# Attention masks seeded into PSUM by ScalarE instead of added by an identity matmul, in both attention layers

A Trainium2 kernel in raw Bass, reviewed for correctness before it was run.

## The reference

~~~python
import math
import jax, jax.numpy as jnp
from jax import lax
import numpy as np
D_MODEL = 2048
BATCH = 1
SEQ = 256
DEPTH = 2
N_MIXERS = 2
N_HEADS = 16
HEAD_DIM = D_MODEL // N_HEADS
DSA_KV_HEADS = 4
DSA_GROUP = N_HEADS // DSA_KV_HEADS
IDX_HEADS = 16
IDX_DIM = 128
TOPK_MAX = 256
Q_BLOCK = 128
D_FF = 5632
CONV_WIDTH = 3
ROPE_THETA = 10000.0
NORM_EPS = 1e-6
N_A_LAYERS = (DEPTH + 1) // 2
N_B_LAYERS = DEPTH // 2
DSA_Q_COLS = N_HEADS * HEAD_DIM
DSA_KV_COLS = DSA_KV_HEADS * HEAD_DIM
DSA_QI_COLS = IDX_HEADS * IDX_DIM
DSA_KI_COLS = IDX_DIM
DSA_WI_COLS = IDX_HEADS
DSA_IN_COLS = DSA_Q_COLS + 2 * DSA_KV_COLS + DSA_QI_COLS + DSA_KI_COLS + DSA_WI_COLS
kernel_name = "hybrid_stickbreaking_dsa_convffn"
def _rmsnorm(x, g):
    xf = x.astype(jnp.float32)
    y = xf * lax.rsqrt(jnp.mean(xf * xf, axis=-1, keepdims=True) + NORM_EPS)
    return (y * g.astype(jnp.float32)).astype(x.dtype)
def _rope_tables(seq_len, dim):
    inv_freq = 1.0 / (ROPE_THETA ** (jnp.arange(0, dim, 2, dtype=jnp.float32) / dim))
    ang = jnp.arange(seq_len, dtype=jnp.float32)[:, None] * inv_freq[None, :]
    return jnp.cos(ang), jnp.sin(ang)
def _rope(x, cos, sin):
    half = x.shape[-1] // 2
    shp = (x.shape[1],) + (1,) * (x.ndim - 3) + (half,)
    c = cos.reshape(shp).astype(x.dtype)
    s = sin.reshape(shp).astype(x.dtype)
    x1, x2 = x[..., :half], x[..., half:]
    return jnp.concatenate([x1 * c - x2 * s, x2 * c + x1 * s], axis=-1)
def _stick_breaking_attention(h, w_qkv, w_o):
    B, S, _ = h.shape
    qkv = (h @ w_qkv).reshape(B, S, 3, N_HEADS, HEAD_DIM)
    q = qkv[:, :, 0].transpose(0, 2, 1, 3)
    k = qkv[:, :, 1].transpose(0, 2, 1, 3)
    v = qkv[:, :, 2].transpose(0, 2, 1, 3)
    nb = S // Q_BLOCK
    q_blocks = q.reshape(B, N_HEADS, nb, Q_BLOCK, HEAD_DIM).transpose(2, 0, 1, 3, 4)
    s_pos = jnp.arange(S)
    scale = 1.0 / math.sqrt(HEAD_DIM)
    def one_block(args):
        qb, bi = args
        t_pos = bi * Q_BLOCK + jnp.arange(Q_BLOCK)
        z = jnp.einsum('bhtd,bhsd->bhts', qb, k).astype(jnp.float32) * scale
        mask = (s_pos[None, :] < t_pos[:, None])[None, None]
        neg_log_1m_beta = jnp.where(mask, jax.nn.softplus(z), 0.0)
        between = lax.cumsum(neg_log_1m_beta, axis=3, reverse=True) - neg_log_1m_beta
        log_a = jax.nn.log_sigmoid(z) - between
        a = jnp.where(mask, jnp.exp(log_a), 0.0)
        return jnp.einsum('bhts,bhsd->bhtd', a.astype(v.dtype), v)
    out = lax.map(one_block, (q_blocks, jnp.arange(nb)))
    out = out.transpose(1, 0, 3, 2, 4).reshape(B, S, N_HEADS * HEAD_DIM)
    return out @ w_o
def _dsa_attention(h, w_in, q_norm_g, k_norm_g, ik_norm_g, w_o):
    B, S, _ = h.shape
    proj = h @ w_in
    o0 = DSA_Q_COLS
    o1 = o0 + DSA_KV_COLS
    o2 = o1 + DSA_KV_COLS
    o3 = o2 + DSA_QI_COLS
    o4 = o3 + DSA_KI_COLS
    q = proj[..., :o0].reshape(B, S, N_HEADS, HEAD_DIM)
    k = proj[..., o0:o1].reshape(B, S, DSA_KV_HEADS, HEAD_DIM)
    v = proj[..., o1:o2].reshape(B, S, DSA_KV_HEADS, HEAD_DIM)
    qi = proj[..., o2:o3].reshape(B, S, IDX_HEADS, IDX_DIM)
    ki = proj[..., o3:o4]
    wi = proj[..., o4:]
    cos, sin = _rope_tables(S, HEAD_DIM)
    q = _rope(_rmsnorm(q, q_norm_g), cos, sin)
    k = _rope(_rmsnorm(k, k_norm_g), cos, sin)
    cos_i, sin_i = _rope_tables(S, IDX_DIM)
    qi = _rope(qi, cos_i, sin_i)
    ki = _rope(_rmsnorm(ki, ik_norm_g), cos_i, sin_i)
    topk = min(TOPK_MAX, S // 4)
    nb = S // Q_BLOCK
    q_b = q.reshape(B, nb, Q_BLOCK, N_HEADS, HEAD_DIM).swapaxes(0, 1)
    qi_b = qi.reshape(B, nb, Q_BLOCK, IDX_HEADS, IDX_DIM).swapaxes(0, 1)
    wi_b = wi.reshape(B, nb, Q_BLOCK, IDX_HEADS).swapaxes(0, 1)
    s_pos = jnp.arange(S)
    b_idx = jnp.arange(B)[:, None, None]
    idx_scale = 1.0 / math.sqrt(IDX_DIM)
    head_w_scale = 1.0 / math.sqrt(IDX_HEADS)
    attn_scale = 1.0 / math.sqrt(HEAD_DIM)
    def one_block(args):
        qb, qib, wib, bi = args
        t_pos = bi * Q_BLOCK + jnp.arange(Q_BLOCK)
        logits = jnp.einsum('bthe,bse->bths', qib, ki).astype(jnp.float32) * idx_scale
        score = jnp.einsum('bths,bth->bts', jax.nn.relu(logits),
                           wib.astype(jnp.float32)) * head_w_scale
        admissible = (s_pos[None, :] <= t_pos[:, None])[None]
        score = jnp.where(admissible, score, -jnp.inf)
        _, sel = lax.top_k(score, topk)
        k_sel = k[b_idx, sel]
        v_sel = v[b_idx, sel]
        valid = sel <= t_pos[None, :, None]
        qg = qb.reshape(B, Q_BLOCK, DSA_KV_HEADS, DSA_GROUP, HEAD_DIM)
        s = jnp.einsum('btgrd,btkgd->btgrk', qg, k_sel).astype(jnp.float32) * attn_scale
        s = jnp.where(valid[:, :, None, None, :], s, -jnp.inf)
        p = jax.nn.softmax(s, axis=-1)
        o = jnp.einsum('btgrk,btkgd->btgrd', p.astype(v.dtype), v_sel)
        return o.reshape(B, Q_BLOCK, N_HEADS * HEAD_DIM)
    out = lax.map(one_block, (q_b, qi_b, wi_b, jnp.arange(nb)))
    out = out.swapaxes(0, 1).reshape(B, S, N_HEADS * HEAD_DIM)
    return out @ w_o
def _conv_ffn(h, w_up, conv_w, conv_b, w_down):
    u = h @ w_up
    S = u.shape[1]
    up = jnp.pad(u, ((0, 0), (CONV_WIDTH - 1, 0), (0, 0)))
    c = conv_b
    for j in range(CONV_WIDTH):
        c = c + up[:, j:j + S] * conv_w[j]
    gate, val = jnp.split(c, 2, axis=-1)
    return (jax.nn.silu(gate) * val) @ w_down
def setup_inputs(seed: int = 0) -> dict:
    key = jax.random.key(seed)
    ks = jax.random.split(key, 16)
    f32 = jnp.float32
    def nrm(k, shape, fan_in):
        return jax.random.normal(k, shape, f32) * (fan_in ** -0.5)
    def gain(k, shape):
        return 1.0 + 0.02 * jax.random.normal(k, shape, f32)
    return {
        "x": jax.random.normal(ks[0], (BATCH, SEQ, D_MODEL), f32),
        "attn_norm_g": gain(ks[1], (DEPTH, D_MODEL)),
        "ffn_norm_g": gain(ks[2], (DEPTH, D_MODEL)),
        "sb_w_qkv": nrm(ks[3], (N_A_LAYERS, D_MODEL, 3 * N_HEADS * HEAD_DIM), D_MODEL),
        "sb_w_o": nrm(ks[4], (N_A_LAYERS, N_HEADS * HEAD_DIM, D_MODEL), N_HEADS * HEAD_DIM),
        "dsa_w_in": nrm(ks[5], (N_B_LAYERS, D_MODEL, DSA_IN_COLS), D_MODEL),
        "dsa_q_norm_g": gain(ks[6], (N_B_LAYERS, HEAD_DIM)),
        "dsa_k_norm_g": gain(ks[7], (N_B_LAYERS, HEAD_DIM)),
        "dsa_ik_norm_g": gain(ks[8], (N_B_LAYERS, IDX_DIM)),
        "dsa_w_o": nrm(ks[9], (N_B_LAYERS, N_HEADS * HEAD_DIM, D_MODEL), N_HEADS * HEAD_DIM),
        "ffn_w_up": nrm(ks[10], (DEPTH, D_MODEL, 2 * D_FF), D_MODEL),
        "ffn_conv_w": nrm(ks[11], (DEPTH, CONV_WIDTH, 2 * D_FF), CONV_WIDTH),
        "ffn_conv_b": 0.01 * jax.random.normal(ks[12], (DEPTH, 2 * D_FF), f32),
        "ffn_w_down": nrm(ks[13], (DEPTH, D_FF, D_MODEL), D_FF),
    }
def reference(x, attn_norm_g, ffn_norm_g, sb_w_qkv, sb_w_o, dsa_w_in, dsa_q_norm_g,
              dsa_k_norm_g, dsa_ik_norm_g, dsa_w_o, ffn_w_up, ffn_conv_w, ffn_conv_b,
              ffn_w_down):
    for i in range(DEPTH):
        h = _rmsnorm(x, attn_norm_g[i])
        j = i // N_MIXERS
        if i % N_MIXERS == 0:
            mix = _stick_breaking_attention(h, sb_w_qkv[j], sb_w_o[j])
        else:
            mix = _dsa_attention(h, dsa_w_in[j], dsa_q_norm_g[j], dsa_k_norm_g[j],
                                 dsa_ik_norm_g[j], dsa_w_o[j])
        x = x + mix
        h = _rmsnorm(x, ffn_norm_g[i])
        x = x + _conv_ffn(h, ffn_w_up[i], ffn_conv_w[i], ffn_conv_b[i], ffn_w_down[i])
    return x
_drawn_inputs = setup_inputs
def setup_inputs(seed=0):
    import zlib
    import numpy as np
    out = dict(_drawn_inputs(seed))
    spreads = {}
    factors = {'dsa_q_norm_g': 8.0, 'dsa_k_norm_g': 8.0, 'dsa_ik_norm_g': 3.512, 'ffn_conv_b': 3.808}
    for name, (base, spread) in spreads.items():
        noise = np.random.default_rng([zlib.crc32(name.encode()), seed]).standard_normal(out[name].shape)
        drawn = base * np.exp(spread * noise) if base else spread * noise
        out[name] = __import__('jax').numpy.asarray(drawn.astype(out[name].dtype))
    for name, factor in factors.items():
        out[name] = (out[name] * factor).astype(out[name].dtype)
    return out
~~~

## The kernel before

This version passed the check below.

Parts that the change does not touch are left out, as marked.

~~~python
from contextlib import ExitStack
import numpy as np
import concourse.bass as bass
from concourse import mybir
F32 = mybir.dt.float32
F32R = mybir.dt.float32r
ALU = mybir.AluOpType
ACT = mybir.ActivationFunctionType
AX = mybir.AxisListType
P = 128
D = 2048
T = 256
KT = D // P
FF = 5632
FT = FF // P
NH = 16
PAIRS = NH // 2
KVH = 4
TOPK = min(256, T // 4)
TI = TOPK
TOPK_STEPS = 2 * (2 + 2 * (TOPK // 8) - 1 + 8)
EPS = 1e-6
ATT_SCALE = float(P) ** -0.5
WI_SCALE = float(P) ** -0.5 * float(NH) ** -0.5
BIG = 1e30
PIECE = 1024
HALF = PIECE // 2
RING = 4
QKV0 = PAIRS * 12
DUOS = (PAIRS - 2) // 2
L0_LAST = QKV0 - 12
WO = 4 * 8
UPG = FF // 512
UP = UPG * 16
DN = 4 * (FT // 2)
# ... lines 36 to 42 left out
BASE_WO = (QKV0, L1_Q + 4 * PAIRS)
NPIECES = BASE_WO[1] + WO + UP + DN
GROUPS = 4 + 2 * UPG + 4
V_GAIN = 0
V_CONV = 4 * KT
V_DSA = V_CONV + 2 * UPG * 32
NV = V_DSA + 3
C_TRI, C_ONE, C_AVG, C_ID, C_SBM, C_CM, C_COS, C_SIN = 0, 128, 256, 384, 512, 640, 1024, 1280
NC = 1536
ZN = 2 * (T + P)
Z1 = 2 * T
def build(nc, x_in, w_all, vecs_in, consts_in, out):
    with ExitStack() as ctx:
        def sb(name, shape, dt=F32, to=ctx):
            return to.enter_context(nc.sbuf_tensor(name, shape, dt))
        def sem(name):
            return ctx.enter_context(nc.semaphore(name))
        psum = ctx.enter_context(nc.psum_tensor("psum", [P, 8, 512], F32))
# ... lines 61 to 68 left out
        part = sb("part", [P, 4, T])
        upad = sb("upad", [P, 4, 264])
        conv = sb("conv", [P, 4, T])
        gates = sb("gates", [P, 4, T])
        with ExitStack() as mlp:
            hid = sb("hid", [P, FT, 2 * T], F32R, mlp)
        att_ctx = ctx.enter_context(ExitStack())
        att = sb("att", [P, NH, 2 * T], F32R, att_ctx)
        cst = sb("cst", [P, NC], F32, att_ctx)
        idr = sb("idr", [P, P], F32R, att_ctx)
        with ExitStack() as l0:
            sbm_r = sb("sbm_r", [P, P], F32R, l0)
            rsq = sb("rsq", [P, T], F32, l0)
            tq = sb("tq", [P, 2, T], F32, l0)
            tk = sb("tk", [P, 2, T], F32, l0)
            q0 = sb("q0", [P, 2, T], F32, l0)
            k0 = sb("k0", [P, 2, T], F32, l0)
            q_hl = sb("q_hl", [P, 2, 2, T], F32R, l0)
            k_hl = sb("k_hl", [P, 2, 2, T], F32R, l0)
            v_hl = sb("v_hl", [P, 2, 2, 512], F32R, l0)
            sp_hl = sb("sp_hl", [P, 2, ZN], F32R, l0)
# ... lines 90 to 104 left out
        rb = sb("rb", [P, 2, T], F32, l1)
        qr = sb("qr", [P, 2, T], F32, l1)
        rl = sb("rl", [P, 2, 384], F32, l1)
        score = sb("score", [P, 384], F32, l1)
        work = sb("work", [P, 384], F32, l1)
        cum = sb("cum", [P, 384], F32, l1)
        ones = sb("ones", [P, 256], F32, l1)
        top8 = sb("top8", [P, 2, 8], F32, l1)
        tk_n = sb("tk_n", [P, 2, 2], F32, l1)
        selm = sb("selm", [P, 384], F32R, l1)
        cmask2 = sb("cmask2", [P, 384], F32, l1)
        pr = sb("pr", [P, 2, 384], F32, l1)
        prt = sb("prt", [P, 2, 384], F32, l1)
        mx = sb("mx", [P, 2, 2], F32, l1)
        nmx = sb("nmx", [P, 2, 2], F32, l1)
        sums = sb("sums", [P, 2, 2], F32, l1)
        rc = sb("rc", [P, 2, 2], F32, l1)
        rope_c = sb("rope_c", [P, 3, T], F32, l1)
        rope_s = sb("rope_s", [P, 3, T], F32, l1)
# ... lines 124 to 128 left out
        gains_in, vecs_in_s, avg_in, cst_in = sem("gains_loaded"), sem("vecs_loaded"), sem("avg_loaded"), sem("cst_loaded")
        x_loaded = [sem(f"x_loaded{g}") for g in range(4)]
        raw_half, x_half, lo_half, hi_half = sem("raw_half"), sem("x_half"), sem("lo_half"), sem("hi_half")
        stored, pads_zero, ones_set, warm_set = sem("stored"), sem("pads_zero"), sem("ones_set"), sem("warm_set")
        xg_tile, col_done, tail_sum, tail_ready, tail_stored = sem("xg_tile"), sem("col_done"), sem("tail_sum"), sem("tail_ready"), sem("tail_stored")
        acc_free, b_copied = sem("acc_free"), sem("b_copied")
        x_ready, sq_ready, sqsum_ready, fold_ready = sem("x_ready"), sem("sq_ready"), sem("sqsum_ready"), sem("fold_ready")
        xhi_ready, xg_ready = sem("xhi_ready"), sem("xg_ready")
        stat_ready, root_ready, rs_ready = sem("stat_ready"), sem("root_ready"), sem("rs_ready")
        rsq_ready, id_ready = sem("rsq_ready"), sem("id_ready")
        ub_copied, up_scaled, tap0, tap1, tap2 = sem("ub_copied"), sem("up_scaled"), sem("tap0"), sem("tap1"), sem("tap2")
        silu_ready, gated, h_hi, h_ready = sem("silu_ready"), sem("gated"), sem("h_hi"), sem("h_ready")
        up_sum = sem("up_sum")
        qb_copied, kb_copied, q_sum, k_sum = sem("qb_copied"), sem("kb_copied"), sem("q_sum"), sem("k_sum")
        q_scaled, k_scaled, q_hi, k_hi = sem("q_scaled"), sem("k_scaled"), sem("q_hi"), sem("k_hi")
        q_ready, k_ready, v_hi, v_ready = sem("q_ready"), sem("k_ready"), sem("v_hi"), sem("v_ready")
        sp_sum, sp_hi, aw_exp, aw_hi = sem("sp_sum"), sem("sp_hi"), sem("aw_exp"), sem("aw_hi")
        z_ready, az_ready, e_ready, l_ready, sp_ready = (sem(n) for n in ("z_ready", "az_ready", "e_ready", "l_ready", "sp_ready"))
        la_ready, a_ready, o_ready = sem("la_ready"), sem("a_ready"), sem("o_ready")
        att_hi, att_ready = sem("att_hi"), sem("att_ready")
        v1_ready, vcur_ready = sem("v1_ready"), sem("vcur_ready")
        tables_ready = sem("tables_ready")
        wi_copied, wi_sum, wi_turned, rcs_s, wis_ready = (sem(n) for n in ("wi_copied", "wi_sum", "wi_turned", "rcs_s", "wis_ready"))
        rb_copied, rb_sum, rb_u, rb_sq = sem("rb_copied"), sem("rb_sum"), sem("rb_u"), sem("rb_sq")
        ms_ready, ln_ready, rsn_ready = sem("ms_ready"), sem("ln_ready"), sem("rsn_ready")
        terms, roped, qr_ready = sem("terms"), sem("roped"), sem("qr_ready")
        lg_ready, rl_ready, sc_half, sc_ready = sem("lg_ready"), sem("rl_ready"), sem("sc_half"), sem("sc_ready")
        topk_s, early_zero = sem("topk_step"), sem("early_zero")
        s_ready, mx_ready, nm_ready, p_ready, rc_ready, pn_ready = (sem(n) for n in ("s_ready", "mx_ready", "nm_ready", "p_ready", "rc_ready", "pn_ready"))
        tr_ready, pt_ready, av_ready = sem("tr_ready"), sem("pt_ready"), sem("av_ready")
        wg = w_all.rearrange("n p k -> p n k")
        tri, neg_one = cst[:, C_TRI:C_TRI + P], cst[:, C_ONE:C_ONE + P]
        avg_h, ident = cst[:, C_AVG:C_AVG + P], cst[:, C_ID:C_ID + P]
        cmask = cst[:, C_CM:C_CM + 384]
        cos_t, sin_t = cst[:, C_COS:C_COS + T], cst[:, C_SIN:C_SIN + T]
        z_all = psum[:, 5:7, :].rearrange("p b c -> p (b c)")[:, 0:ZN]
        THREE = ((0, 0), (0, 1), (1, 0))
        at, width = (0, 128), (128, 256)
# ... lines 167 to 175 left out
        def _(sp_q):
# ... lines 177 to 187 left out
            with sp_q.Fori(0, loops) as i:
                for s in range(RING):
                    sp_q.wait_ge(lo_ready, i * RING + s + 1)
                    sp_q.dma_start(raw[:, s, :], wg[:, bass.ds(i * RING + RING + s, 1), :]).then_inc(raw_full[s], 16)
            for n in range(RING * (loops + 1), NPIECES):
                sp_q.wait_ge(lo_ready, n - RING + 1)
                sp_q.dma_start(raw[:, n % RING, :], wg[:, n, :]).then_inc(raw_full[n % RING], 16)
            for ct in range(4):
                sp_q.wait_ge(tail_ready, ct + 1)
                sp_q.dma_start(out[:, 12 + ct, :], xres[:, 12 + ct, :]).then_inc(tail_stored, 16)
            sp_q.wait_ge(tail_stored, 64)
        @block.gpsimd
        def _(pool):
            pool.memset(part[:, 0:2, :], 0.0).then_inc(warm_set, 1)
            pool.memset(upad[:, :, 0:2], 0.0).then_inc(pads_zero, 1)
            for g in range(3):
                pool.wait_ge(x_ready, 12 + g + 1)
                pool.dma_start(out[:, 4 * g:4 * g + 4, :], xres[:, 4 * g:4 * g + 4, :]).then_inc(stored, 16)
            pool.wait_ge(stored, 48)
        @block.scalar
        def _(act):
            def split(c, i=None, per=0):
                if c >= NPIECES:
                    return
                act.wait_ge(raw_full[c % RING], times(i, 16 * per // RING) + 16 * (c // RING + 1))
                if c >= RING or i is not None:
                    act.wait_ge(piece_used, times(i, per) + c - RING + 1)
                act.copy(w_hi[:, c % RING, :], raw[:, c % RING, :]).then_inc(hi_ready, 1)
            def norm(m, g):
                if m == 0:
# ... lines 218 to 222 left out
                if m:
                    if g > 1:
                        act.wait_ge(sqsum_ready, 3 * m + g - 1)
                    act.activation(conv[:, :, :] if g else gates[:, :, :], xres[:, 4 * g:4 * g + 4, :], ACT.Square).then_inc(sq_ready, 1)
            def root(m, bank):
                act.wait_ge(stat_ready, m + 1)
                act.activation(rs[:, 0:T + 2], psum[:, bank, 0:T + 2], ACT.Sqrt, bias=eps_ap).then_inc(root_ready, 1)
            def copy_b(group, bank0, last_piece):
                act.wait_ge(piece_used, last_piece + 1)
                if group:
                    act.wait_ge(x_ready, group)
                act.copy(part[:, :, :], psum[:, bank0:bank0 + 4, T:2 * T]).then_inc(b_copied, 1)
            def out_groups(base, per, m, e0=0, tail=None, head=None):
                for g in range(4):
# ... lines 237 to 249 left out
            act.wait_ge(raw_half, 16)
            act.copy(w_hi[:, 0, 0:HALF], raw[:, 0, 0:HALF]).then_inc(hi_half, 1)
            act.wait_ge(gains_in, 16)
            act.wait_ge(x_half, 16)
            for k in range(2):
                act.activation(xg[:, k, 0:T], xres[:, k, :], ACT.Copy, scale=gain(0, k)).then_inc(xhi_ready, 1)
            act.wait_ge(raw_full[0], 16)
            act.copy(w_hi[:, 0, HALF:], raw[:, 0, HALF:]).then_inc(hi_ready, 1)
            act.wait_ge(x_loaded[0], 16)
            for k in range(2, 4):
# ... lines 260 to 265 left out
            def l0_ab(j):
                act.wait_ge(la_ready, j + 1)
                if not isinstance(j, int) or j > 0:
                    act.wait_ge(a_ready, j)
                act.activation(aw[:, :], z_all, ACT.Exp).then_inc(aw_exp, 1)
                act.wait_ge(aw_exp, j + 1)
                if not isinstance(j, int) or j > 0:
                    act.wait_ge(o_ready, j)
                act.copy(aw_hl[:, 0, :], aw[:, :]).then_inc(aw_hi, 1)
            def l0_out(j):
                act.wait_ge(o_ready, j + 1)
                act.copy(att[:, bass.ds(2 * j, 2), 0:T], psum[:, 7, :].rearrange("p (h t) -> p h t", h=2)).then_inc(att_hi, 1)
            def q_copy(j, bank, last_piece):
                act.wait_ge(piece_used, last_piece + 1)
                if not isinstance(j, int) or j > 0:
                    act.wait_ge(q_ready, j)
                act.copy(tq[:, :, :], psum[:, bank:bank + 2, T:2 * T]).then_inc(qb_copied, 1)
            def k_copy(j, bank, last_piece):
                act.wait_ge(piece_used, last_piece + 1)
                if not isinstance(j, int) or j > 0:
                    act.wait_ge(k_ready, j)
                act.copy(tk[:, :, :], psum[:, bank:bank + 2, T:2 * T]).then_inc(kb_copied, 1)
            def q_high(j):
                act.wait_ge(q_scaled, j + 1)
                if not isinstance(j, int) or j > 0:
                    act.wait_ge(z_ready, j)
                act.copy(q_hl[:, :, 0, :], q0[:, :, :]).then_inc(q_hi, 1)
            def k_high(j):
                act.wait_ge(k_scaled, j + 1)
                if not isinstance(j, int) or j > 0:
                    act.wait_ge(z_ready, j)
                act.copy(k_hl[:, :, 0, :], k0[:, :, :]).then_inc(k_hi, 1)
            def softplus(j):
                act.wait_ge(z_ready, j + 1)
                if not isinstance(j, int) or j > 0:
                    act.wait_ge(sp_sum, j)
                act.activation(az[:, :], z_all, ACT.Abs).then_inc(az_ready, 1)
                act.wait_ge(az_ready, j + 1)
                act.activation(az[:, :], az[:, :], ACT.Exp, scale=-1.0).then_inc(e_ready, 1)
                act.wait_ge(e_ready, j + 1)
                act.activation(az[:, :], az[:, :], ACT.Ln, bias=1.0).then_inc(l_ready, 1)
            def softplus_high(j):
                act.wait_ge(sp_sum, j + 1)
                if not isinstance(j, int) or j > 0:
                    act.wait_ge(la_ready, j)
                act.copy(sp_hl[:, 0, :], sp[:, :]).then_inc(sp_hi, 1)
            def v_high(j, last_piece, places):
                act.wait_ge(piece_used, last_piece + 1)
# ... lines 314 to 331 left out
            def l0_first():
                for e in range(12):
                    split(e + RING)
                    if e == 0:
                        act.dma_start(cst[:, :], consts_in[:, 0:NC]).then_inc(cst_in, 16)
                        act.dma_start(vecs[:, V_CONV:NV + 1], vecs_in[:, V_CONV:]).then_inc(vecs_in_s, 16)
                    if e == 1:
                        norm(0, 3)
                    if e in (2, 3):
                        for g in (2 * e - 4, 2 * e - 3):
                            act.activation(early_sq[g], xres[:, 4 * g:4 * g + 4, :], ACT.Square).then_inc(sq_ready, 1)
                    if e == 4:
                        act.wait_ge(cst_in, 16)
                        act.copy(idr[:, :], ident)
                        act.copy(tri_r[:, :], tri)
                        act.copy(neg_r[:, :], neg_one)
                        act.copy(sbm_r[:, :], cst[:, C_SBM:C_SBM + P]).then_inc(id_ready, 1)
                    if e == 6:
                        q_copy(0, 0, 6)
                    if e == 7:
                        k_copy(0, 2, 7)
                    if e == 8:
                        act.wait_ge(vecs_in_s, 16)
                        root(0, 7)
                        act.preload_act_table_set("natural_log_exp_and_others")
                    if e == 9:
# ... lines 358 to 420 left out
            def up_slot(layer, i, e, base):
# ... lines 422 to 424 left out
                if e in (7, 15):
                    act.wait_ge(piece_used, base + 16 * i + e + 1)
                    act.copy(part[:, :, :], psum[:, 4 * val:4 * val + 4, T:2 * T]).then_inc(ub_copied, 1)
                if e in (8, 16):
                    act.wait_ge(up_scaled, u + 1)
# ... lines 430 to 436 left out
                if e == 19:
                    act.wait_ge(gated, f + 1)
                    act.copy(hid[:, bass.ds(4 * i, 4), 0:T], gates[:, :, :]).then_inc(h_hi, 1)
            def mlp_layer(layer):
                base = BASE_WO[layer] + WO
# ... lines 442 to 454 left out
            mlp_layer(0)
            act.dma_start(cst[:, :], consts_in[:, 0:NC]).then_inc(cst_in, 16)
            def evac_index(B, bank0, last_piece):
                act.wait_ge(piece_used, last_piece + 1)
                if not (isinstance(B, int) and B == 0):
                    act.wait_ge(qr_ready, B)
                n = T - TI
                act.copy(tu[:, :, TI:T], psum[:, bank0:bank0 + 2, n:2 * n]).then_inc(rb_copied, 1)
            def evac(B, bank0, nh, last_piece, nb):
                act.wait_ge(piece_used, last_piece + 1)
                act.wait_ge(qr_ready, B)
                act.copy(tu[:, 0:nh, :], psum[:, bank0:bank0 + nh, T:2 * T]).then_inc(rb_copied, 1)
                if nb is not None:
                    act.wait_ge(rb_u, nb + 1)
                    act.activation(usq[:, 0:nh, :], tu[:, 0:nh, :], ACT.Square).then_inc(rb_sq, 1)
            def norm_scale(nh, nb):
                act.wait_ge(ms_ready, nb + 1)
                act.activation(rsn[:, 0:nh, :], psum[:, 5, 0:nh * T].rearrange("p (h t) -> p h t", h=nh), ACT.Ln, bias=eps_ap).then_inc(ln_ready, 1)
                act.wait_ge(ln_ready, nb + 1)
                act.activation(rsn[:, 0:nh, :], rsn[:, 0:nh, :], ACT.Exp, scale=-0.5).then_inc(rsn_ready, 1)
            def relu(t):
                act.wait_ge(lg_ready, t + 1)
                act.wait_ge(sc_ready, t + 1)
                act.activation(rl[:, :, :], psum[:, 6:8, 0:384], ACT.Relu).then_inc(rl_ready, 1)
            def exps(t):
                act.wait_ge(nm_ready, t + 1)
                for h in range(2):
                    for th in range(2):
                        c = slice(at[th], at[th] + width[th])
                        last = act.activation(pr[:, h, c], psum[:, 6 + h, c], ACT.Exp, bias=nmx[:, th, h:h + 1], scale=ATT_SCALE,
                                              accum_out=sums[:, th, h:h + 1])
                last.then_inc(p_ready, 1)
            def prt_copy(t):
                act.wait_ge(tr_ready, t + 1)
                act.copy(prt[:, :, :], psum[:, 6:8, 0:384]).then_inc(pt_ready, 1)
            def out_hi(t):
                act.wait_ge(av_ready, t + 1)
                act.copy(att[:, bass.ds(2 * t, 2), 0:T], psum[:, 4, :].rearrange("p (h t) -> p h t", h=2)).then_inc(att_hi, 1)
            def set_v(g):
                act.copy(v_cur[:, :, :], v_all[:, :, bass.ds(g * P, P)]).then_inc(vcur_ready, 1)
            for e in range(4):
                split(L1_QI0 + e + RING)
                if e == 0:
                    norm(2, 3)
                    act.wait_ge(cst_in, 32)
                    act.copy(idr[:, :], ident).then_inc(id_ready, 1)
            evac_index(0, 0, L1_QI0 + 3)
            for e in range(4):
                split(L1_KI + e + RING)
                if e == 0:
                    root(2, 4)
                    act.preload_act_table_set("natural_log_exp_and_others")
                if e == 1:
                    evac(1, 2, 1, L1_KI + 1, 0)
            act.wait_ge(piece_used, L1_KI + 4)
            act.copy(wi_t[:, :], psum[:, 3, T:2 * T]).then_inc(wi_copied, 1)
            def block1(B, i, per, par, nb, prev_norm, t_relu, t_soft, t_av, base, v_g=None):
                for e in range(4):
                    if e == 0 and v_g is not None:
                        set_v(v_g)
                    if e == 0 and t_soft is not None:
                        exps(t_soft)
                    if e == 0 and t_relu is not None:
                        relu(t_relu)
                    split(base + e + RING, i, per)
                    if e == 1 and prev_norm is not None:
                        norm_scale(prev_norm[1], prev_norm[0])
                    if e == 2 and t_soft is not None:
                        prt_copy(t_soft)
                    if e == 3 and nb is None:
                        evac_index(B, 2 * par, base + times(i, per) + 3)
                    elif e == 3:
                        evac(B, 2 * par, 2, base + times(i, per) + 3, nb)
                    if e == 3:
                        if t_av is not None:
                            out_hi(t_av)
            block1(2, None, 0, 0, None, (0, 1), None, None, None, L1_QI)
            with act.Fori(0, 3) as i:
                block1(3 + 2 * i, i, 8, 1, None, None, 2 * i, None, None, L1_QI + 4)
# ... lines 534 to 536 left out
                    relu(6 + e // 4)
                split(L1_V + e + RING)
            act.wait_ge(piece_used, L1_V + 8)
            for st in range(2):
                last = act.activation(v_all[:, st, :], psum[:, 2 + st, :], ACT.Copy, scale=rs[:, T + st:T + st + 1])
            last.then_inc(v1_ready, 1)
            block1(9, None, 0, 0, 1, None, None, None, None, L1_K)
            block1(10, None, 0, 1, 2, (1, 2), None, None, None, L1_K + 4)
            block1(11, None, 0, 0, 3, (2, 2), None, None, None, L1_Q)
            block1(12, None, 0, 1, 4, (3, 2), None, None, None, L1_Q + 4)
            with act.Fori(0, 3) as i:
                block1(13 + 2 * i, i, 8, 0, 5 + 2 * i, (4 + 2 * i, 2), None, 2 * i, 2 * i, L1_Q + 8, v_g=i)
                block1(14 + 2 * i, i, 8, 1, 6 + 2 * i, (5 + 2 * i, 2), None, 2 * i + 1, 2 * i + 1, L1_Q + 12)
            def l1_head(e):
                if e == 0:
                    set_v(3)
                    exps(6)
                if e == 3:
                    exps(7)
# ... lines 556 to 568 left out
        def _(dve):
# ... lines 570 to 603 left out
            def add_group(o, g, bank0):
                dve.wait_ge(b_copied, o + 1)
                dve.tensor_tensor(part[:, :, :], psum[:, bank0:bank0 + 4, 0:T], part[:, :, :], ALU.add).then_inc(acc_free, 1)
                dve.wait_ge(acc_free, GROUPS * (o // 8) + (4 + 2 * UPG) * (o // 4 % 2) + g + 1)
                dve.tensor_tensor(xres[:, 4 * g:4 * g + 4, :], xres[:, 4 * g:4 * g + 4, :], part[:, :, :], ALU.add).then_inc(x_ready, 1)
            def out_groups(base, per, m, e0=0, tail=None, head=None):
                for g in range(4):
# ... lines 611 to 620 left out
            def add_last():
                for ct in range(4):
                    dve.wait_ge(col_done, ct + 1)
                    dve.tensor_tensor(part[:, ct, :], psum[:, 4 + ct, 0:T], xres[:, 12 + ct, :], ALU.add).then_inc(tail_sum, 1)
                    dve.wait_ge(tail_sum, ct + 1)
                    dve.tensor_tensor(xres[:, 12 + ct, :], psum[:, 4 + ct, T:2 * T], part[:, ct, :], ALU.add).then_inc(tail_ready, 1)
            dve.wait_ge(hi_half, 1)
            dve.tensor_tensor(w_lo[:, 0, 0:HALF], raw[:, 0, 0:HALF], f32(w_hi[:, 0, 0:HALF]), ALU.subtract).then_inc(lo_half, 1)
# ... lines 629 to 645 left out
            def l0_aw_lo(j):
                dve.wait_ge(aw_hi, j + 1)
                dve.tensor_tensor(aw_hl[:, 1, :], aw[:, :], f32(aw_hl[:, 0, :]), ALU.subtract).then_inc(a_ready, 1)
            def over_heads(ap, n=2):
                return ap.unsqueeze(1).to_broadcast([P, n, T])
            def q_add(j, bank):
                dve.wait_ge(qb_copied, j + 1)
                dve.tensor_tensor(tq[:, :, :], psum[:, bank:bank + 2, 0:T], tq[:, :, :], ALU.add).then_inc(q_sum, 1)
            def q_scale(j):
                dve.wait_ge(q_sum, j + 1)
                dve.tensor_tensor(q0[:, :, :], tq[:, :, :], over_heads(rsq[:, :]), ALU.mult).then_inc(q_scaled, 1)
            def q_low(j):
                dve.wait_ge(q_hi, j + 1)
                dve.tensor_tensor(q_hl[:, :, 1, :], q0[:, :, :], f32(q_hl[:, :, 0, :]), ALU.subtract).then_inc(q_ready, 1)
            def k_add(j, bank):
                dve.wait_ge(kb_copied, j + 1)
                dve.tensor_tensor(tk[:, :, :], psum[:, bank:bank + 2, 0:T], tk[:, :, :], ALU.add).then_inc(k_sum, 1)
                dve.wait_ge(k_sum, j + 1)
                dve.tensor_tensor(k0[:, :, :], tk[:, :, :], over_heads(rs[:, 0:T]), ALU.mult).then_inc(k_scaled, 1)
            def k_low(j):
                dve.wait_ge(k_hi, j + 1)
                dve.tensor_tensor(k_hl[:, :, 1, :], k0[:, :, :], f32(k_hl[:, :, 0, :]), ALU.subtract).then_inc(k_ready, 1)
            def softplus_sum(j):
                dve.wait_ge(l_ready, j + 1)
# ... lines 670 to 691 left out
            def l0_first():
                for e in range(12):
# ... lines 694 to 703 left out
                    if e == 8:
                        recip(0)
                        dve.wait_ge(rs_ready, 1)
                        dve.tensor_scalar(rsq[:, :], rs[:, 0:T], ATT_SCALE, None, ALU.mult).then_inc(rsq_ready, 1)
                        dve.wait_ge(rsq_ready, 1)
                        q_scale(0)
# ... lines 710 to 935 left out
            for e in range(4):
# ... lines 937 to 939 left out
                if e == 2:
# ... lines 941 to 946 left out
                    dve.memset(score[:, :], 0.0).then_inc(sc_ready, 1)
                    dve.memset(qr[:, :, 0:TI], 0.0).then_inc(early_zero, 1)
                    dve.memset(ones[:, :], 1.0).then_inc(ones_set, 1)
                    dve.wait_ge(ones_set, 1)
# ... lines 951 to 962 left out
            dve.tensor_tensor(wi_t[:, :], psum[:, 3, 0:T], wi_t[:, :], ALU.add).then_inc(wi_sum, 1)
            def block1(B, i, per, par, nb, prev, t_score, t_soft, t_av, base, extra=None):
                for e in range(4):
                    if e == 0 and t_soft is not None:
# ... lines 967 to 1029 left out
        def _(pe):
            def mm(o, lhsT, rhs, start=False):
                return pe.matmul(o, lhsT, rhs, start=start, stop=True, skip_group_check=True)
            def proj(c, i, per, bank0, act_in, kts, k0_, cols, first, by_tile=False, by_col=False):
                if by_tile:
                    pe.wait_ge(lo_half, 1)
# ... lines 1036 to 1064 left out
            def proj_tokens(c, i, per, places, kts, k0_, cols, first):
# ... lines 1066 to 1076 left out
                last.then_inc(piece_used, 1)
            def stat(m, bank):
                pe.wait_ge(fold_ready, 2 * (m + 1))
                if m == 0:
# ... lines 1081 to 1084 left out
                last.then_inc(stat_ready, 1)
            def settle(bank):
                for n in range(3):
                    mm(psum[:, bank, 0:T], xg[:, 0, 0:P], xg[:, 1, 0:T], True)
# ... lines 1089 to 1095 left out
                        if g == 0:
                            ready(e)
                        final = layer and n0 and g == 3 and e == per - 1
                        proj(base + g * per + e, None, 0, 4 * (g % 2), src, 2, 2 * e, 512, e == 0, by_col=final)
                        if tail and g == 0:
                            tail(e)
            def l0_logits(j):
                pe.wait_ge(q_ready, j + 1)
                pe.wait_ge(k_ready, j + 1)
                if not (isinstance(j, int) and j == 0):
                    pe.wait_ge(a_ready, j)
                for h in range(2):
                    for n, (kp, qp) in enumerate(THREE):
                        new = h == 0 and n == 0
                        mm(psum[:, 5, h * T:(h + 1) * T], k_hl[:, h, kp, 0:P], q_hl[:, h, qp, :], new)
                        mm(psum[:, 6, h * P:(h + 1) * P], k_hl[:, h, kp, P:T], q_hl[:, h, qp, P:T], new)
                mask = sbm_r[:, :].unsqueeze(1).to_broadcast([P, 2, P])
                mm(psum[:, 5, :].rearrange("p (h t) -> p h t", h=2)[:, :, 0:P], idr[:, :], mask)
                mm(psum[:, 6, 0:T].rearrange("p (h t) -> p h t", h=2), idr[:, :], mask).then_inc(z_ready, 1)
            def l0_tri(j):
                pe.wait_ge(sp_ready, j + 1)
                late = psum[:, 5, :].rearrange("p (h t) -> p h t", h=2)[:, :, P:T]
                for part_ in range(2):
                    mm(psum[:, 5, :], tri_r[:, :], sp_hl[:, part_, 0:Z1])
                    mm(late, neg_r[:, :], sp_hl[:, part_, Z1:ZN].rearrange("p (h t) -> p h t", h=2))
                    last = mm(psum[:, 6, 0:T], tri_r[:, :], sp_hl[:, part_, Z1:ZN])
                last.then_inc(la_ready, 1)
            def l0_av(j, n_v, off):
                pe.wait_ge(a_ready, j + 1)
                pe.wait_ge(v_ready, n_v)
                if not (isinstance(j, int) and j == 0):
# ... lines 1127 to 1142 left out
            def l0_first():
                for e in range(12):
                    if e in (2, 4, 6):
                        pe.wait_ge(xg_ready, e // 2)
                    if e < 8:
                        q = e // 2
                        proj(e, None, 0, e % 2 * 2, xg, 4, 4 * q, 256, q == 0, by_tile=e == 0)
                    else:
                        v_single(e, e - 8)
                    if e == 8:
                        stat(0, 7)
                pe.wait_ge(id_ready, 1)
            def l0_two(i):
                c0, a = 12, 2 * i + 1
                for e in range(24):
                    if e == 0:
                        pe.wait_ge(q_ready, a)
                    if e == 4:
                        pe.wait_ge(k_ready, a)
                    if e == 8:
                        pe.wait_ge(q_ready, a + 1)
# ... lines 1164 to 1187 left out
                        pe.wait_ge(k_ready, j)
                    if e < 8:
                        proj(L0_LAST + e, None, 0, e // 4 * 2, xg, 4, 4 * q, 256, q == 0)
                    else:
                        v_single(L0_LAST + e, q)
                    l0_before(e, j - 1, DUOS + 1)
                    if e == 10:
                        l0_logits(j)
            pe.wait_ge(warm_set, 1)
            for n in range(6):
                mm(psum[:, 7, 0:T], part[:, 0, 0:P], part[:, 1, :], True)
            l0_first()
            with pe.Fori(0, DUOS) as i:
                l0_two(i)
            l0_last()
            def l0_tail(e):
                if e == 1:
                    l0_tri(PAIRS - 1)
                if e == 3:
                    l0_av(PAIRS - 1, DUOS + 2, T)
            def wo0_ready(e):
                if e == 0:
                    pe.wait_ge(k_ready, PAIRS)
                pe.wait_ge(att_ready, e + 1)
            out_groups(BASE_WO[0], 0, 8, att, 0, wo0_ready, l0_tail)
# ... lines 1213 to 1232 left out
            mlp_layer(0)
            def mean_squares(nh, nb):
                pe.wait_ge(rb_sq, nb + 1)
                if not (isinstance(nb, int) and nb == 0):
                    pe.wait_ge(rsn_ready, nb)
                mm(psum[:, 5, 0:nh * T], avg_h, usq[:, 0:nh, :], True).then_inc(ms_ready, 1)
            def turn_wi():
                pe.wait_ge(wi_sum, 1)
# ... lines 1241 to 1243 left out
            def logits(t):
                pe.wait_ge(qr_ready, t + 2)
                if isinstance(t, int) and t == 0:
                    pe.wait_ge(early_zero, 1)
                else:
                    pe.wait_ge(rl_ready, t)
                for h in range(2):
                    mm(psum[:, 6 + h, 0:P], qr[:, h, 0:P], ki[:, 0:P], True)
                    last = mm(psum[:, 6 + h, P:384], qr[:, h, P:T], ki[:, :])
                last.then_inc(lg_ready, 1)
            def scores(t, g):
                pe.wait_ge(qr_ready, t + 12)
                if isinstance(t, int) and t == 0:
                    pe.wait_ge(rl_ready, PAIRS)
                    pe.wait_ge(topk_s, TOPK_STEPS)
                else:
                    pe.wait_ge(pt_ready, t)
                for h in range(2):
                    b = 6 + h
                    mm(psum[:, b, 0:P], qr[:, h, 0:P], k_all[:, bass.ds(g, 1), 0:P], True)
                    mm(psum[:, b, P:384], qr[:, h, P:T], k_all[:, bass.ds(g, 1), :])
                    last = mm(psum[:, b, 0:384], idr[:, :], selm[:, :])
                last.then_inc(s_ready, 1)
            def transposes(t):
                pe.wait_ge(pn_ready, t + 1)
                for h in range(2):
                    for o, c in ((0, 0), (1, 1), (2, 2)):
                        last = pe.transpose(psum[:, 6 + h, o * P:(o + 1) * P], pr[:, h, c * P:(c + 1) * P], ident)
                last.then_inc(tr_ready, 1)
            def values(t, n_v):
                pe.wait_ge(pt_ready, t + 1)
                pe.wait_ge(vcur_ready, n_v)
                pe.wait_ge(att_ready, PAIRS + t)
                o = psum[:, 4, :].rearrange("p (h t) -> p h t", h=2)
                mm(o, v_cur[:, 0, :], prt[:, :, 0:T], True)
                mm(o[:, :, P:T], v_cur[:, 1, :], prt[:, :, T:384]).then_inc(av_ready, 1)
            def block1(B, i, per, par, prev_nh, prev_nb, t_log, t_score, g_score, t_tr, n_v, base):
                if isinstance(B, int) and B == 9:
                    pe.wait_ge(rb_sum, 9)
# ... lines 1283 to 1343 left out
            def wo1_ready(e):
                if e == 0:
                    pe.wait_ge(rb_sum, 19)
                pe.wait_ge(att_ready, PAIRS + e + 1)
            out_groups(BASE_WO[1], 1, 8, att, 0, wo1_ready, l1_tail)
            mlp_layer(1)
# ... lines 1350 to 1369 left out
def kernel(x, attn_norm_g, ffn_norm_g, sb_w_qkv, sb_w_o, dsa_w_in, dsa_q_norm_g, dsa_k_norm_g, dsa_ik_norm_g, dsa_w_o,
# ... lines 1371 to 1410 left out
    aps = {n: nc.dram_tensor(n, v.shape, F32, kind="ExternalInput").ap() for n, v in ins.items()}
    out = nc.dram_tensor("out_t", (P, KT, T), F32, kind="ExternalOutput").ap()
# ... lines 1413 to 1417 left out
~~~

## The change

The causal mask of layer 0 and the top-k selection mask of layer 1 used to be added to the logits by an extra matmul against an identity. The change has ScalarE copy the mask into the PSUM banks beforehand, and the logit matmuls then run without `start`, so they accumulate onto it. Two warm-up matmuls set the written-bits of banks 5 and 6. The layer 1 transposes are reflagged so that they leave the bits of their whole 384-column range set. This removes PE work and the `idr` and `sbm_r` tensors.

~~~diff
--- before.py
+++ after.py
@@ -74,11 +74,10 @@
             hid = sb("hid", [P, FT, 2 * T], F32R, mlp)
         att_ctx = ctx.enter_context(ExitStack())
         att = sb("att", [P, NH, 2 * T], F32R, att_ctx)
         cst = sb("cst", [P, NC], F32, att_ctx)
-        idr = sb("idr", [P, P], F32R, att_ctx)
         with ExitStack() as l0:
-            sbm_r = sb("sbm_r", [P, P], F32R, l0)
+            seed = sb("seed", [P, ZN], F32, l0)
             rsq = sb("rsq", [P, T], F32, l0)
             tq = sb("tq", [P, 2, T], F32, l0)
             tk = sb("tk", [P, 2, T], F32, l0)
             q0 = sb("q0", [P, 2, T], F32, l0)
@@ -110,9 +109,9 @@
         cum = sb("cum", [P, 384], F32, l1)
         ones = sb("ones", [P, 256], F32, l1)
         top8 = sb("top8", [P, 2, 8], F32, l1)
         tk_n = sb("tk_n", [P, 2, 2], F32, l1)
-        selm = sb("selm", [P, 384], F32R, l1)
+        selm = sb("selm", [P, 384], F32, l1)
         cmask2 = sb("cmask2", [P, 384], F32, l1)
         pr = sb("pr", [P, 2, 384], F32, l1)
         prt = sb("prt", [P, 2, 384], F32, l1)
         mx = sb("mx", [P, 2, 2], F32, l1)
@@ -134,9 +133,9 @@
         acc_free, b_copied = sem("acc_free"), sem("b_copied")
         x_ready, sq_ready, sqsum_ready, fold_ready = sem("x_ready"), sem("sq_ready"), sem("sqsum_ready"), sem("fold_ready")
         xhi_ready, xg_ready = sem("xhi_ready"), sem("xg_ready")
         stat_ready, root_ready, rs_ready = sem("stat_ready"), sem("root_ready"), sem("rs_ready")
-        rsq_ready, id_ready = sem("rsq_ready"), sem("id_ready")
+        rsq_ready, seed_zero, mask_set, bits_set = sem("rsq_ready"), sem("seed_zero"), sem("mask_set"), sem("bits_set")
         ub_copied, up_scaled, tap0, tap1, tap2 = sem("ub_copied"), sem("up_scaled"), sem("tap0"), sem("tap1"), sem("tap2")
         silu_ready, gated, h_hi, h_ready = sem("silu_ready"), sem("gated"), sem("h_hi"), sem("h_ready")
         up_sum = sem("up_sum")
         qb_copied, kb_copied, q_sum, k_sum = sem("qb_copied"), sem("kb_copied"), sem("q_sum"), sem("k_sum")
@@ -153,8 +152,9 @@
         ms_ready, ln_ready, rsn_ready = sem("ms_ready"), sem("ln_ready"), sem("rsn_ready")
         terms, roped, qr_ready = sem("terms"), sem("roped"), sem("qr_ready")
         lg_ready, rl_ready, sc_half, sc_ready = sem("lg_ready"), sem("rl_ready"), sem("sc_half"), sem("sc_ready")
         topk_s, early_zero = sem("topk_step"), sem("early_zero")
+        z_seeded, s_seeded = sem("z_seeded"), sem("s_seeded")
         s_ready, mx_ready, nm_ready, p_ready, rc_ready, pn_ready = (sem(n) for n in ("s_ready", "mx_ready", "nm_ready", "p_ready", "rc_ready", "pn_ready"))
         tr_ready, pt_ready, av_ready = sem("tr_ready"), sem("pt_ready"), sem("av_ready")
         wg = w_all.rearrange("n p k -> p n k")
         tri, neg_one = cst[:, C_TRI:C_TRI + P], cst[:, C_ONE:C_ONE + P]
@@ -199,8 +199,9 @@
         @block.gpsimd
         def _(pool):
             pool.memset(part[:, 0:2, :], 0.0).then_inc(warm_set, 1)
             pool.memset(upad[:, :, 0:2], 0.0).then_inc(pads_zero, 1)
+            pool.memset(seed[:, 0:Z1], 0.0).then_inc(seed_zero, 1)
             for g in range(3):
                 pool.wait_ge(x_ready, 12 + g + 1)
                 pool.dma_start(out[:, 4 * g:4 * g + 4, :], xres[:, 4 * g:4 * g + 4, :]).then_inc(stored, 16)
             pool.wait_ge(stored, 48)
@@ -271,8 +272,10 @@
                 act.wait_ge(aw_exp, j + 1)
                 if not isinstance(j, int) or j > 0:
                     act.wait_ge(o_ready, j)
                 act.copy(aw_hl[:, 0, :], aw[:, :]).then_inc(aw_hi, 1)
+                if not isinstance(j, int) or j < PAIRS - 1:
+                    act.copy(z_all, seed[:, :]).then_inc(z_seeded, 1)
             def l0_out(j):
                 act.wait_ge(o_ready, j + 1)
                 act.copy(att[:, bass.ds(2 * j, 2), 0:T], psum[:, 7, :].rearrange("p (h t) -> p h t", h=2)).then_inc(att_hi, 1)
             def q_copy(j, bank, last_piece):
@@ -341,12 +344,18 @@
                         for g in (2 * e - 4, 2 * e - 3):
                             act.activation(early_sq[g], xres[:, 4 * g:4 * g + 4, :], ACT.Square).then_inc(sq_ready, 1)
                     if e == 4:
                         act.wait_ge(cst_in, 16)
-                        act.copy(idr[:, :], ident)
                         act.copy(tri_r[:, :], tri)
                         act.copy(neg_r[:, :], neg_one)
-                        act.copy(sbm_r[:, :], cst[:, C_SBM:C_SBM + P]).then_inc(id_ready, 1)
+                        act.wait_ge(seed_zero, 1)
+                        sbm = cst[:, C_SBM:C_SBM + P].unsqueeze(1).to_broadcast([P, 2, P])
+                        act.copy(seed[:, 0:Z1].rearrange("p (h t) -> p h t", h=2)[:, :, 0:P], sbm)
+                        act.copy(seed[:, Z1:ZN].rearrange("p (h t) -> p h t", h=2), sbm).then_inc(mask_set, 1)
+                    if e == 5:
+                        act.wait_ge(mask_set, 1)
+                        act.wait_ge(bits_set, 1)
+                        act.copy(z_all, seed[:, :]).then_inc(z_seeded, 1)
                     if e == 6:
                         q_copy(0, 0, 6)
                     if e == 7:
                         k_copy(0, 2, 7)
@@ -475,8 +484,10 @@
             def relu(t):
                 act.wait_ge(lg_ready, t + 1)
                 act.wait_ge(sc_ready, t + 1)
                 act.activation(rl[:, :, :], psum[:, 6:8, 0:384], ACT.Relu).then_inc(rl_ready, 1)
+            def seed_scores():
+                act.copy(psum[:, 6:8, 0:384], selm[:, :].unsqueeze(1).to_broadcast([P, 2, 384])).then_inc(s_seeded, 1)
             def exps(t):
                 act.wait_ge(nm_ready, t + 1)
                 for h in range(2):
                     for th in range(2):
@@ -486,8 +497,11 @@
                 last.then_inc(p_ready, 1)
             def prt_copy(t):
                 act.wait_ge(tr_ready, t + 1)
                 act.copy(prt[:, :, :], psum[:, 6:8, 0:384]).then_inc(pt_ready, 1)
+                if not isinstance(t, int) or t < PAIRS - 1:
+                    act.wait_ge(pt_ready, t + 1)
+                    seed_scores()
             def out_hi(t):
                 act.wait_ge(av_ready, t + 1)
                 act.copy(att[:, bass.ds(2 * t, 2), 0:T], psum[:, 4, :].rearrange("p (h t) -> p h t", h=2)).then_inc(att_hi, 1)
             def set_v(g):
@@ -496,9 +510,8 @@
                 split(L1_QI0 + e + RING)
                 if e == 0:
                     norm(2, 3)
                     act.wait_ge(cst_in, 32)
-                    act.copy(idr[:, :], ident).then_inc(id_ready, 1)
             evac_index(0, 0, L1_QI0 + 3)
             for e in range(4):
                 split(L1_KI + e + RING)
                 if e == 0:
@@ -507,9 +520,9 @@
                 if e == 1:
                     evac(1, 2, 1, L1_KI + 1, 0)
             act.wait_ge(piece_used, L1_KI + 4)
             act.copy(wi_t[:, :], psum[:, 3, T:2 * T]).then_inc(wi_copied, 1)
-            def block1(B, i, per, par, nb, prev_norm, t_relu, t_soft, t_av, base, v_g=None):
+            def block1(B, i, per, par, nb, prev_norm, t_relu, t_soft, t_av, base, v_g=None, first_seed=False):
                 for e in range(4):
                     if e == 0 and v_g is not None:
                         set_v(v_g)
                     if e == 0 and t_soft is not None:
@@ -520,8 +533,12 @@
                     if e == 1 and prev_norm is not None:
                         norm_scale(prev_norm[1], prev_norm[0])
                     if e == 2 and t_soft is not None:
                         prt_copy(t_soft)
+                    if e == 2 and first_seed:
+                        act.wait_ge(rl_ready, PAIRS)
+                        act.wait_ge(topk_s, TOPK_STEPS)
+                        seed_scores()
                     if e == 3 and nb is None:
                         evac_index(B, 2 * par, base + times(i, per) + 3)
                     elif e == 3:
                         evac(B, 2 * par, 2, base + times(i, per) + 3, nb)
@@ -542,9 +559,9 @@
             last.then_inc(v1_ready, 1)
             block1(9, None, 0, 0, 1, None, None, None, None, L1_K)
             block1(10, None, 0, 1, 2, (1, 2), None, None, None, L1_K + 4)
             block1(11, None, 0, 0, 3, (2, 2), None, None, None, L1_Q)
-            block1(12, None, 0, 1, 4, (3, 2), None, None, None, L1_Q + 4)
+            block1(12, None, 0, 1, 4, (3, 2), None, None, None, L1_Q + 4, first_seed=True)
             with act.Fori(0, 3) as i:
                 block1(13 + 2 * i, i, 8, 0, 5 + 2 * i, (4 + 2 * i, 2), None, 2 * i, 2 * i, L1_Q + 8, v_g=i)
                 block1(14 + 2 * i, i, 8, 1, 6 + 2 * i, (5 + 2 * i, 2), None, 2 * i + 1, 2 * i + 1, L1_Q + 12)
             def l1_head(e):
@@ -1101,18 +1118,14 @@
                             tail(e)
             def l0_logits(j):
                 pe.wait_ge(q_ready, j + 1)
                 pe.wait_ge(k_ready, j + 1)
-                if not (isinstance(j, int) and j == 0):
-                    pe.wait_ge(a_ready, j)
+                pe.wait_ge(z_seeded, j + 1)
                 for h in range(2):
-                    for n, (kp, qp) in enumerate(THREE):
-                        new = h == 0 and n == 0
-                        mm(psum[:, 5, h * T:(h + 1) * T], k_hl[:, h, kp, 0:P], q_hl[:, h, qp, :], new)
-                        mm(psum[:, 6, h * P:(h + 1) * P], k_hl[:, h, kp, P:T], q_hl[:, h, qp, P:T], new)
-                mask = sbm_r[:, :].unsqueeze(1).to_broadcast([P, 2, P])
-                mm(psum[:, 5, :].rearrange("p (h t) -> p h t", h=2)[:, :, 0:P], idr[:, :], mask)
-                mm(psum[:, 6, 0:T].rearrange("p (h t) -> p h t", h=2), idr[:, :], mask).then_inc(z_ready, 1)
+                    for kp, qp in THREE:
+                        mm(psum[:, 5, h * T:(h + 1) * T], k_hl[:, h, kp, 0:P], q_hl[:, h, qp, :])
+                        last = mm(psum[:, 6, h * P:(h + 1) * P], k_hl[:, h, kp, P:T], q_hl[:, h, qp, P:T])
+                last.then_inc(z_ready, 1)
             def l0_tri(j):
                 pe.wait_ge(sp_ready, j + 1)
                 late = psum[:, 5, :].rearrange("p (h t) -> p h t", h=2)[:, :, P:T]
                 for part_ in range(2):
@@ -1150,9 +1163,8 @@
                     else:
                         v_single(e, e - 8)
                     if e == 8:
                         stat(0, 7)
-                pe.wait_ge(id_ready, 1)
             def l0_two(i):
                 c0, a = 12, 2 * i + 1
                 for e in range(24):
                     if e == 0:
@@ -1193,9 +1205,12 @@
                     l0_before(e, j - 1, DUOS + 1)
                     if e == 10:
                         l0_logits(j)
             pe.wait_ge(warm_set, 1)
-            for n in range(6):
+            for bank in (5, 6):
+                last = mm(psum[:, bank, :], part[:, 0, 0:P], part[:, 0:2, :], True)
+            last.then_inc(bits_set, 1)
+            for n in range(2):
                 mm(psum[:, 7, 0:T], part[:, 0, 0:P], part[:, 1, :], True)
             l0_first()
             with pe.Fori(0, DUOS) as i:
                 l0_two(i)
@@ -1252,24 +1267,20 @@
                     last = mm(psum[:, 6 + h, P:384], qr[:, h, P:T], ki[:, :])
                 last.then_inc(lg_ready, 1)
             def scores(t, g):
                 pe.wait_ge(qr_ready, t + 12)
-                if isinstance(t, int) and t == 0:
-                    pe.wait_ge(rl_ready, PAIRS)
-                    pe.wait_ge(topk_s, TOPK_STEPS)
-                else:
-                    pe.wait_ge(pt_ready, t)
+                pe.wait_ge(s_seeded, t + 1)
                 for h in range(2):
                     b = 6 + h
-                    mm(psum[:, b, 0:P], qr[:, h, 0:P], k_all[:, bass.ds(g, 1), 0:P], True)
-                    mm(psum[:, b, P:384], qr[:, h, P:T], k_all[:, bass.ds(g, 1), :])
-                    last = mm(psum[:, b, 0:384], idr[:, :], selm[:, :])
+                    mm(psum[:, b, 0:P], qr[:, h, 0:P], k_all[:, bass.ds(g, 1), 0:P])
+                    last = mm(psum[:, b, P:384], qr[:, h, P:T], k_all[:, bass.ds(g, 1), :])
                 last.then_inc(s_ready, 1)
             def transposes(t):
                 pe.wait_ge(pn_ready, t + 1)
                 for h in range(2):
-                    for o, c in ((0, 0), (1, 1), (2, 2)):
-                        last = pe.transpose(psum[:, 6 + h, o * P:(o + 1) * P], pr[:, h, c * P:(c + 1) * P], ident)
+                    for c in range(3):
+                        last = pe.matmul(psum[:, 6 + h, c * P:(c + 1) * P], pr[:, h, c * P:(c + 1) * P], ident, start=c == 0, stop=True,
+                                         is_transpose=True, skip_group_check=True)
                 last.then_inc(tr_ready, 1)
             def values(t, n_v):
                 pe.wait_ge(pt_ready, t + 1)
                 pe.wait_ge(vcur_ready, n_v)
~~~

## The check

The check is the build for the chip, then a run in the instruction-level simulator with its race detector on. The run must end, and the outputs must be finite and agree with the reference within bounds. The ways it can end:

A. it passes
B. a data race: two accesses to the same memory (SBUF, PSUM or DRAM) that nothing orders, a PSUM bank conflict among them
C. a semaphore race: a wait that different increments can meet, or an increment or clear that is not ordered with a wait and can change what the wait sees
D. deadlock or hang: instructions wait on each other for ever, whether the build finds the cycle, the simulator stops, or the run times out
E. NaN or inf turns up in an output or on the way
F. wrong values: finite, but they differ from the reference by more than the check allows
G. a read of memory that was never written or still holds another tile's data, or an access out of bounds
H. the build refuses the kernel: no space, an operand or instruction that the hardware rules do not allow, or a check of the builder such as low-precision accumulation
I. the chip stops the program with an error

## The review, before the run

**Written-bits, layer 0.** By the PSUM page of the Trainium skill, a ScalarE write leaves the bits alone, and a matmul without `first_mm` adds only where a bit is set.
- `mm(psum[:, bank, :], part[:, 0, 0:P], part[:, 0:2, :], True)` writes 512 columns on 128 partitions of banks 5 and 6, so every bit is set. `part[:, 0:2, :]` is zeroed and covered by `warm_set`.
- After the warm-up, the visible layer 0 matmuls up to the last `l0_logits`, other than `l0_logits` and `l0_tri`, which do not start, use banks 0–3 and 7. Any v work in banks 5 or 6 would already have clashed with live logits in the old version.

**Written-bits, layer 1.**
- The last `logits` starts on 0:P and then writes P:384, so all 384 bits of banks 6 and 7 are set before the first seed.
- Three transposes that each started would leave only the last 128 columns set. The new code starts only at `c == 0`; chunks 1 and 2 overwrite clear bits and set them. The same page says an fp32 transpose sets bits, and `pr` and `ident` are F32. Safe if the simulator follows that.

**Seed layout.** `seed` is 768 wide. In 0:512, each head has the mask on queries 0:P and zero on P:T. In 512:768 both heads are masked. This matches banks 5 and 6 of `l0_logits`. Every column is written: the pool memset covers 0:Z1 and the ScalarE copy covers Z1:ZN.

**z_seeded.** There is one increment at `e == 5`, then one per `l0_ab(j)` for j = 0..6, eight in all. `l0_logits(j)` waits for j+1, at most 8. The increment follows `aw_hi` with no new wait, and the old `a_ready` wait came later in the same chain, so no cycle is added.

**Order on banks 5 and 6.** Seeding follows the `aw_exp` wait, so the Exp read is done. `la_ready` covers the PE writes. DVE's read precedes `sp_sum`, `sp_ready` and `la_ready`.

**s_seeded.** There is one from `first_seed` and one from `prt_copy(t)` for t = 0..6, eight in all, against t+1 up to 8. Reuse of banks 6 and 7 is ordered by `act.wait_ge(pt_ready, t + 1)`. DVE's max read precedes `nm_ready`, then exps and transposes.

**Dropped id_ready.** `tri_r` and `neg_r` now carry no increment, but the later ScalarE increments `mask_set` and `z_seeded` cover them in FIFO order, as `id_ready` did. In layer 1, PE reads of `ident` and `avg_h` are ordered through `rb_sq` and `wi_sum`, after ScalarE waited `cst_in` 32.

**Space.** `seed` adds 3072 B; `sbm_r` and `idr` return 1024 B. With the likely hidden tensors, att + cst + layer 0 comes to about 90112 B, which is the size of `hid` (44 × 2048). The peak should not grow. Net four more semaphores is harmless.

**Numerics.** `selm` in F32 keeps its value. Large negative plus logit is the same sum in another order, and softplus of a masked entry is still zero. F32 writes satisfy the PSUM write-dtype rule.

**Least trusted place.** `act.wait_ge(topk_s, TOPK_STEPS)` now blocks ScalarE at `e == 2` of block 12; before, only PE blocked there. All 50 DVE steps must finish without needing ScalarE's later `split` or `evac` at `e == 3`. DVE's block 12 work up to `e == 2` needs only splits and `norm_scale` already issued. If the hidden DVE schedule put a top-k step after its `e == 3` low split, this would be a cycle. Twenty-five paired steps at two per slot from block 9 would end at block 12, `e == 0`, which is early enough, but that spread is inferred.

Chances: A 72%, B 4%, C 1%, D 9%, E 2%, F 6%, G 1%, H 4%, I 1%.

Forecast: A

## The result

The version passed the check. It also gave the right result on a Trainium2 chip.

## Why

The outcome is a pass, and a right result on a chip. No earlier try or run with a part left out is shown, so each "would have" below is reasoning and was not run.

**Bits of banks 5 and 6.** A ScalarE write does not change the written-bits, so a nonzero seed survives only if they are already set. That is what the PSUM page of the Trainium skill states.
- `mm(psum[:, bank, :], part[:, 0, 0:P], part[:, 0:2, :], True)` writes 512 columns from 128 stationary columns. Every bit of both banks is therefore set.
- `act.wait_ge(bits_set, 1)` puts the first seed after it.
- `l0_logits` has lost its start, and `l0_tri` never had one, so the bits stay set for all pairs unless a matmul in the lines left out starts there.
- A start left on the first logit matmul would have cleared the bank's bits. The seed would then have been overwritten wherever a matmul wrote.

**Bits of banks 6 and 7.** `logits` starts on 0:P and then writes P:384, which leaves 384 bits set before the first seed. The transposes share these banks and come before every later seed.
- With `start=c == 0`, chunk 0 clears the bank and overwrites. Chunks 1 and 2 find clear bits, overwrite and set them.
- With start on all three chunks, only columns 256 to 383 would have kept their bits. `scores` would then have overwritten the mask in the first 256 columns.
- With start on none, fp32 transposes that add as matmuls do would have been added to the scores.
- The same page records that an fp32 transpose sets bits, and `pr` and `ident` are F32.

**Order of seed and use, layer 0.** The copy in `l0_ab` follows `act.wait_ge(aw_exp, j + 1)`, so the Exp has finished reading `z_all`. PE then waits on `pe.wait_ge(z_seeded, j + 1)`. There is one increment at `e == 5` and one for each of pairs 0 to 6, which makes eight. The last wait is for eight.

**Order of seed and use, layer 1.** `act.wait_ge(pt_ready, t + 1)` puts the seed after the copy that empties banks 6 and 7. The first seed waits for `rl_ready`, so the last `relu` has read the banks, and for `topk_s`, the wait under which the old `scores` read `selm`. There is one increment from `first_seed` and seven from `prt_copy`, against `pe.wait_ge(s_seeded, t + 1)` with t up to 7. Without the guard `t < PAIRS - 1`, an extra seed would have landed in banks 6 and 7 after the last `scores` and transposes.

**Building the seed.** The pool zeroes columns 0:512. `act.wait_ge(seed_zero, 1)` orders the mask copy after that, and the second copy fills 512:768. Every column is written, and `mask_set` is awaited before the first read. Without the `seed_zero` wait, the memset and the mask copy would have been two unordered writes to the same bytes.

**The new stall.** ScalarE, in place of PE, now waits for `TOPK_STEPS`, which is 2 × (2 + 16 − 1 + 8) = 50. The wait stands after `split` at `e == 2` and before the split and `evac` at `e == 3`. The run ended, so DVE reaches its fiftieth step without those later instructions.

**Not settled.** The printed code does not show where DVE's top-k steps lie in its blocks, nor who else uses banks 5 and 6 in layer 0 or banks 6 and 7 in layer 1. Only the pass and the chip result speak for them.

## On a chip

A simulator pass leaves open whether silicon keeps the written-bits under ScalarE writes and sets them under fp32 transposes as the simulator does. The Trainium skill's PSUM page reports both as measured on trn2, and the result states that this version was right on a chip. How often it was run there is not shown.

## The review in hindsight

The forecast was right. The deciding step was following the bits and not only the data: the two 512-column matmuls for banks 5 and 6, the last `logits` for banks 6 and 7, and then "The new code starts only at `c == 0`; chunks 1 and 2 overwrite clear bits and set them."

One step was looser than it reads: "Any v work in banks 5 or 6 would already have clashed with live logits in the old version." The old version started both banks afresh in every `l0_logits`. A started matmul placed before the first logits, or between the Exp and the next logits, would have been harmless there. In the new version it could clear the bits or overwrite the seed. The run closes this; the argument did not.

The space estimate, with its "likely hidden tensors", and the spread of the top-k steps were also inferences. The latter was labelled as one, and both agree with the outcome.

## What to carry to other kernels

When a mask or bias is written into PSUM by ScalarE or VectorE and matmuls are to add to it, check for every column and quadrant that the TensorE writes before the seed leave its written-bit set, and that no start falls between the seed and the last matmul that adds to it. Include transposes that share the bank: each start clears the bits of the whole bank in the quadrants it writes, not just those of its own columns, and a transpose of 1- or 2-byte elements clears them whatever its flag. Then count the seeds against the waits of the matmuls, first and last trip included. If a wait has moved to another engine, see what that engine still owes to those it now waits for.
